# A change to a kernel

A Trainium2 kernel in Tile. Each change is traced through the code before it is run; then its result is given, and at the end why.

## The inputs

From the reference program:

~~~python
D_MODEL = 2048
BATCH = 1
SEQ = 256
DEPTH = 2
CHUNK = 64
N_GROUPS = 4
W_G = D_MODEL // N_GROUPS
D_MIX = N_GROUPS * W_G
GMLP_BLOCK = 128
GMLP_HEADS = 4
GMLP_HEAD_DIM = W_G // GMLP_HEADS
MLA_NOPE = 128
MLA_ROPE = 64
MLA_V = 128
MLA_HEADS = W_G // MLA_V
Q_LORA = 3 * D_MODEL // 16
KV_LORA = D_MODEL // 8
ROPE_THETA = 10000.0
Q_BLOCK = 128
SCONV_K = 3
CONF_K = 31
D_FF = 11 * D_MODEL // 4
FFN_K = 3
LN_EPS = 1e-5
RMS_EPS = 1e-6
ALPHA = (2.0 * DEPTH) ** 0.25
BETA = (8.0 * DEPTH) ** -0.25
IN_WIDTHS = (2 * W_G, Q_LORA, KV_LORA, MLA_ROPE, W_G, W_G, W_G, 2 * W_G)
IN_COLS = sum(IN_WIDTHS)
IN_SPLITS = tuple(sum(IN_WIDTHS[:i + 1]) for i in range(len(IN_WIDTHS) - 1))
kernel_name = "hybrid_headgroup_streaming_encoder"
_drawn_inputs = setup_inputs
def setup_inputs(seed: int = 0) -> dict:
    key = jax.random.key(seed)
    ks = jax.random.split(key, 32)
    L = DEPTH
    def nrm(k, shape, scale):
        return jax.random.normal(k, shape, jnp.float32) * scale
    return {
        "x": nrm(ks[0], (BATCH, SEQ, D_MODEL), 1.0),
        "c": nrm(ks[1], (BATCH, D_MODEL), 1.0),
        "w_mod": nrm(ks[2], (L, D_MODEL, 6 * D_MODEL), 0.5 * D_MODEL ** -0.5),
        "b_mod": nrm(ks[3], (L, 6 * D_MODEL), 0.01),
        "w_in": nrm(ks[4], (L, D_MODEL, IN_COLS), D_MODEL ** -0.5),
        "gmlp_ln_g": 1.0 + nrm(ks[5], (L, W_G), 0.02),
        "gmlp_ln_b": nrm(ks[6], (L, W_G), 0.02),
        "gmlp_w_s": nrm(ks[7], (L, GMLP_HEADS, GMLP_BLOCK, GMLP_BLOCK), GMLP_BLOCK ** -0.5),
        "gmlp_b_s": nrm(ks[8], (L, GMLP_HEADS, GMLP_BLOCK), 0.02),
        "mla_q_norm": 1.0 + nrm(ks[9], (L, Q_LORA), 0.02),
        "mla_w_uq": nrm(ks[10], (L, Q_LORA, MLA_HEADS * (MLA_NOPE + MLA_ROPE)), Q_LORA ** -0.5),
        "mla_kv_norm": 1.0 + nrm(ks[11], (L, KV_LORA), 0.02),
        "mla_w_ukv": nrm(ks[12], (L, KV_LORA, MLA_HEADS * (MLA_NOPE + MLA_V)), KV_LORA ** -0.5),
        "sconv_w": nrm(ks[13], (L, SCONV_K, W_G), SCONV_K ** -0.5),
        "conf_w_dw": nrm(ks[14], (L, CONF_K, W_G), CONF_K ** -0.5),
        "conf_b_dw": nrm(ks[15], (L, W_G), 0.02),
        "conf_ln_g": 1.0 + nrm(ks[16], (L, W_G), 0.02),
        "conf_ln_b": nrm(ks[17], (L, W_G), 0.02),
        "w_out": nrm(ks[18], (L, D_MIX, D_MODEL), BETA * D_MIX ** -0.5),
        "post_mix_g": 1.0 + nrm(ks[19], (L, D_MODEL), 0.02),
        "post_mix_b": nrm(ks[20], (L, D_MODEL), 0.02),
        "ffn_w_up": nrm(ks[21], (L, D_MODEL, 2 * D_FF), D_MODEL ** -0.5),
        "ffn_w_conv": nrm(ks[22], (L, FFN_K, D_FF), FFN_K ** -0.5),
        "ffn_b_conv": nrm(ks[23], (L, D_FF), 0.02),
        "ffn_w_down": nrm(ks[24], (L, D_FF, D_MODEL), BETA * D_FF ** -0.5),
        "post_ffn_g": 1.0 + nrm(ks[25], (L, D_MODEL), 0.02),
        "post_ffn_b": nrm(ks[26], (L, D_MODEL), 0.02),
    }
def setup_inputs(seed=0):
    import zlib
    import numpy as np
    out = dict(_drawn_inputs(seed))
    spreads = {}
    factors = {'b_mod': 4.303,
     'gmlp_ln_g': 8.0,
     'gmlp_ln_b': 8.0,
     'gmlp_b_s': 8.0,
     'mla_q_norm': 8.0,
     'mla_kv_norm': 8.0,
     'conf_b_dw': 8.0,
     'conf_ln_g': 8.0,
     'conf_ln_b': 8.0,
     'ffn_b_conv': 7.922}
    for name, (base, spread) in spreads.items():
        noise = np.random.default_rng([zlib.crc32(name.encode()), seed]).standard_normal(out[name].shape)
        drawn = base * np.exp(spread * noise) if base else spread * noise
        out[name] = __import__('jax').numpy.asarray(drawn.astype(out[name].dtype))
    for name, factor in factors.items():
        out[name] = (out[name] * factor).astype(out[name].dtype)
    return out
~~~

## The kernel

This version passes the check below. Parts that the changes do not touch are left out, as marked.

~~~python
from contextlib import ExitStack
import concourse.bass as bass
import concourse.tile as tile
from concourse import mybir
from concourse._compat import with_exitstack
F32 = mybir.dt.float32
F32R = mybir.dt.float32r
AF = mybir.ActivationFunctionType
ALU = mybir.AluOpType
AX = mybir.AxisListType
P = 128
D = 2048
S = 256
DEPTH = 2
W_G = 512
KT = D // P
D_FF = 5632
NF = D_FF // P
Q_LORA = 384
KV_LORA = 256
HEADS = 4
IN_COLS = 4288
C_UV, C_Q, C_SB, C_SC, C_AG = 0, 1024, 1728, 2240, 3264
ALPHA = (2.0 * DEPTH) ** 0.25
LN_EPS = 1e-5
RMS_EPS = 1e-6
ATT_SCALE = 192.0 ** -0.5
NEG = -1e30
SHIFT_M, SCALE_M, GATE_M, SHIFT_F, SCALE_F, GATE_F = range(6)
RATES = [
    dict(B=1.3, attend=1.3, C=1.9, out=1.0, out_next=1.55, out_last=0.0, up=0.7, down=0.7, down_next=0.7, down_last=0.0),
    dict(D=1.0, U=0.0, V=0.0, B=0.0, C=0.0, E=0.9, attend=0.0, out=0.6, out_next=0.6, out_last=0.0, up=0.3, down=0.7, down_next=0.7, down_last=0.0),
]
STEPS = [
    dict(B=1, C=6, out=2, up=2),
    dict(U=7, B=4, C=4, E=8, out=0, up=2),
]
PLAIN_UNITS = 2
MODS_AHEAD = 3
BATCHES = ((0, 4), (4, 4), (8, 4), (12, 4))
FEED_US, BLOCK_US, LEAD_US = 2.7, 0.432, 6.0
UQ_ORDER = [h * 192 + c for h in range(4) for c in range(128)] + [h * 192 + 128 + c for h in range(4) for c in range(64)]
PARAMS = 16 + 2 * (96 + 153 + 176)
class Packed:
    def __init__(self, nc, name, size):
        self.flat = nc.dram_tensor(f"in_{name}_dram", (size,), F32, kind="ExternalInput").ap()
        self.size, self.at, self.plan = size, 0, []
    def take(self, width, cut):
        at = self.at
        self.at += P * width
        assert self.at <= self.size
        self.plan.append((at, width, cut))
        return self.flat[at : at + P * width].rearrange("(p c) -> p c", p=P)
    def array(self, a):
        import numpy as np
        assert self.at == self.size == a.size
        flat = np.empty(self.size, np.float32)
        for at, width, cut in self.plan:
            flat[at : at + P * width] = cut(a).reshape(-1)
        return flat
def rows_of(l, k0, nk, c0, width):
    return lambda a: a[l, k0 * P : (k0 + nk) * P, c0 : c0 + width].reshape(nk, P, width).transpose(1, 0, 2)
@with_exitstack
def encoder_kernel(ctx: ExitStack, tc: tile.TileContext, A: dict, consts: bass.AP, out: bass.AP):
    nc = tc.nc
    pe, act, dve, pool = nc.tensor, nc.scalar, nc.vector, nc.gpsimd
    keep = ctx.enter_context(tc.tile_pool(name="keep", bufs=1))
    rawp = ctx.enter_context(tc.tile_pool(name="rawp", bufs=4))
    splitp = ctx.enter_context(tc.tile_pool(name="splitp", bufs=4))
    tmpp = ctx.enter_context(tc.tile_pool(name="tmpp", bufs=4))
    actp = ctx.enter_context(tc.tile_pool(name="actp", bufs=10))
    slotp = ctx.enter_context(tc.tile_pool(name="slotp", bufs=11))
    smallp = ctx.enter_context(tc.tile_pool(name="smallp", bufs=2))
    accp = ctx.enter_context(tc.tile_pool(name="accp", bufs=6, space=bass.MemoryType.PSUM))
    gatep = ctx.enter_context(tc.tile_pool(name="gatep", bufs=2))
    dramp = ctx.enter_context(tc.tile_pool(name="dramp", bufs=4, space=bass.MemoryType.DRAM))
    msp = ctx.enter_context(tc.tile_pool(name="msp", bufs=2, space=bass.MemoryType.PSUM))
    def raw_tile(name):
        return rawp.tile([P, 2048], F32, tag="raw", name=name)
    def tmp_tile(name):
        return tmpp.tile([P, 512], F32, tag="tmp", name=name)
    def ms_tile(name):
        return msp.tile([P, 512], F32, tag="ms", name=name)
    def acc_tile(name):
        return accp.tile([P, 512], F32, tag="acc", name=name)
    def mm(o, lhsT, rhs, start, stop):
        pe.matmul(o, lhsT, rhs, start=start, stop=stop, skip_group_check=True)
    def ident_act(o, i, scale, bias):
        return act.activation(out=o, in_=i, func=AF.Identity, scale=scale, bias=bias)
    def slot(name, dtype=F32):
        return slotp.tile([P, 1024], dtype, tag="slot", name=name)
    cst = keep.tile([P, 1024], F32, name="cst")
    nc.sync.dma_start(out=cst[:, 0:128], in_=consts[:, 0:128])
    ident = cst[:, 0:128]
    rot = cst[:, 128:256]
# ... lines 96 to 99 left out
    ones_r = keep.tile([P, P], F32R, name="ones")
    ones = ones_r.bitcast(F32)
    pool.memset(ones, 1.0)
    mhalf = keep.tile([P, 4], F32, name="mhalf")
    pool.memset(mhalf, -0.5)
    rms_eps = keep.tile([P, 2], F32, name="rms_eps")
    pool.memset(rms_eps[:, 0:1], RMS_EPS / ATT_SCALE**2)
    pool.memset(rms_eps[:, 1:2], RMS_EPS)
    def power(o, i):
        return pool.tensor_tensor(out=o, in0=i, in1=mhalf[:, : i.shape[1]], op=ALU.pow)
    X = []
    for t in range(2):
        x_t = keep.tile([P, D], F32, name=f"x{t}")
        X.append(x_t)
    par = keep.tile([P, -(-PARAMS // 16) * 16], F32, name="par")
    nc.sync.dma_start(out=par[:, 0:112], in_=A["params"][:, 0:112])
    crow = raw_tile("crow")
    nc.sync.dma_start(out=crow[0:1, :], in_=A["c"])
    for t in range(2):
        nc.sync.dma_start(out=X[t], in_=A["x"][0, t * P : (t + 1) * P, :])
    crep = keep.tile([P, D], F32, name="crep")
    for i in range(4):
        ps = acc_tile("ps_c")
        mm(ps, ones[0:1, :], crow[0:1, i * 512 : (i + 1) * 512], True, True)
        act.activation(out=crep[:, i * 512 : (i + 1) * 512], in_=ps, func=AF.Silu)
    at = [16 + l * 425 for l in range(DEPTH)]
    bcol = [par[:, at[l] : at[l] + 96] for l in range(DEPTH)]
    PM = [par[:, at[l] + 96 : at[l] + 249] for l in range(DEPTH)]
    PF = [par[:, at[l] + 249 : at[l] + 425] for l in range(DEPTH)]
    def plus_one(l, *ms):
        for m in ms:
            b = bcol[l][:, m * KT : (m + 1) * KT]
            dve.tensor_scalar(out=b, in0=b, scalar1=1.0, scalar2=None, op0=ALU.add)
    plus_one(0, SCALE_M)
    def rest_of_constants():
        nc.sync.dma_start(out=par[:, 112:PARAMS], in_=A["params"][:, 112:PARAMS])
        nc.sync.dma_start(out=cst[:, 128:1024], in_=consts[:, 128:1024])
        plus_one(0, SCALE_F, GATE_M, GATE_F)
        plus_one(1, SCALE_M, SCALE_F, GATE_M, GATE_F)
    MOD = {}
# ... lines 140 to 142 left out
    def mod_block(l, m, kt, col):
        raw = raw_tile("wmod")
        c0 = m * D + kt * P
        nc.sync.dma_start(out=raw, in_=A["w_mod"].take(D, lambda a: a[l, :, c0 : c0 + P].T))
        i = dve.scalar_tensor_tensor(
            out=raw, in0=raw, scalar=1.0, in1=crep, op0=ALU.mult, op1=ALU.mult, accum_out=col
        )
        held(i, "mod")
        return i
    GATE = {}
    closed = []
    GATES = [(l, m) for l in range(DEPTH) for m in (GATE_M, GATE_F)]
    chores = []
    def chore():
        if chores and chores[0]():
            chores.pop(0)
    def mod_stream(order):
        for l, m in order:
            yield from column_steps(l, m)
        while chores:
            yield
            chore()
    def column_steps(l, m):
        sums = keep.tile([P, KT], F32, name=f"sums_{l}_{m}")
        for kt in range(KT):
            last_step[0] = mod_block(l, m, kt, sums[:, kt : kt + 1]).ins.name
            if kt == KT - 1:
                cols = keep.tile([P, KT], F32, name=f"mod_{l}_{m}")
# ... lines 171 to 177 left out
    def gate_rows(l, m, cols):
        line = dramp.tile([KT, P], F32, name=f"line_{l}_{m}")
        def turn():
            if pace["phase"] == "up":
                return False
            ps = ms_tile("ps_gate")
            pe.transpose(ps[0:KT, 0:P], cols, ident)
            rows = keep.tile([KT, P], F32, tag="rows", name=f"rows_{l}_{m}")
            act.copy(rows, ps[0:KT, 0:P])
            nc.scalar.dma_start(out=line, in_=rows)
            return True
        def spread():
            if GATES.index((l, m)) > len(closed) + 1:
                return False
            g = gatep.tile([P, D], F32, tag="gate", name=f"gate_{l}_{m}")
            nc.sync.dma_start(out=g, in_=line.rearrange("k c -> (k c)").partition_broadcast(P))
            GATE[(l, m)] = g
            return True
# ... lines 196 to 201 left out
    def phase(l, name):
        pace["phase"] = name
        pace["rate"] = RATES[l][name]
    def pump():
        pace["credit"] += pace["rate"]
        while pace["credit"] >= 1.0:
            pace["credit"] -= 1.0
            next(mods, None)
    def need(l, m):
        rows = m in (GATE_M, GATE_F)
        while (l, m) not in GATE if rows else (l, m, KT - 1) not in MOD:
            if rows and (l, m, KT - 1) in MOD:
                before = len(chores)
                chore()
                assert len(chores) < before
            else:
                assert next(mods, "end") != "end"
# ... lines 219 to 221 left out
    def flush():
        while pending:
            pending.pop(0)()
    def drain_background():
        while background:
            background.pop(0)()
    def stream(load, products, bg=0):
        item = load()
        flush()
        pending.append(lambda: products(item))
        pump()
        for _ in range(min(bg, len(background))):
            background.pop(0)()
    hold = {"cast": [None, 0], "split": [None, 0], "mod": [None, 0]}
    def held(i, kind):
        name, n = hold[kind]
        if n > 0:
            hold[kind][1] = n - 1
            tc.add_manual_dep(i.ins, name, order_dep, reason="the norm is what the next products wait for")
    exact_turn = [0]
    def weights(w, k0, nk, c0, width, exact=False, spare=0):
        w, l = w
        n = nk * width
        if exact:
            parts, per = [], min(nk, max(1, 1024 // width))
            for k in range(0, nk, per):
                if spare:
                    r = slot("wexact")
                else:
                    tag = ("whi", "wlo")[exact_turn[0] % 2]
                    exact_turn[0] += 1
                    r = splitp.tile([P, 1024], F32, tag=tag, name="wexact")
# ... lines 254 to 258 left out
        raw = raw_tile("wraw")
# ... lines 260 to 262 left out
        for k in range(0, nk, per):
# ... lines 264 to 266 left out
            else:
                hi = splitp.tile([P, 1024], F32R, tag="whi", name="whi")
                lo = splitp.tile([P, 1024], F32R, tag="wlo", name="wlo")
# ... lines 270 to 276 left out
    def act_pair(name):
        both = actp.tile([P, 4 * S], F32R, tag="act", name=name).rearrange("p (k h t) -> p k h t", k=2, h=2)
        return [both[:, :, 0, :], both[:, :, 1, :], both]
    hT = []
    def new_hT():
        hT[:] = [act_pair("hT") for _ in range(KT // 2)]
    def split(dst, src):
        hi, lo = dst[:2]
        act.copy(hi, src)
        dve.tensor_tensor(out=lo, in0=src, in1=hi.bitcast(F32), op=ALU.subtract)
    def group(w, c0, width, name, then, ntm=0, nk=2, hF=None, bg=0, spare=0):
        ncm = (width - 512 * ntm) // P
        box = {}
        def products(item, u):
# ... lines 291 to 309 left out
            for k, (hi, lo) in enumerate(item):
                kt = u * nk + k
                st, sp = kt == 0, kt == KT - 1
                for i in range(ntm):
                    off = slice(ncm * P + i * 512, ncm * P + (i + 1) * 512)
                    for t in range(2):
# ... lines 316 to 319 left out
                        else:
# ... lines 321 to 323 left out
                            mm(o, xl, hi[:, off], False, sp)
        def load(u, spare=spare):
            return weights(w, u * nk, nk, c0, width, hF is not None, spare if u == 0 else 0)
        def end():
            then(box["c"], box["t"])
        return KT // nk, load, products, end, bg
    def group2(w, c0, name, then, bg=0, spare=0, apart=False):
        nk = 4
        box = {}
        def products(item, u):
# ... lines 334 to 349 left out
            for part in (range(0, 2), range(2, 4)):
                for k, (hi, lo) in enumerate(item):
                    kt = u * nk + k
                    both = box["h"][kt // 2][2][:, kt % 2, :, :]
                    for i in part:
# ... lines 355 to 357 left out
                        mm(o[:, :S], lo[:, off], both[:, 0, :], False, kt == KT - 1)
        def load(u):
            return weights(w, u * nk, nk, c0, 512, False, spare if u == 0 else 0)
        return KT // nk, load, products, lambda: then(box["c"]), bg
    def latent_group(w, c0, name, then, hF=None, bg=0):
        nk = 2
        box = {}
        def products(item, u):
# ... lines 366 to 369 left out
            for k, (hi, lo) in enumerate(item):
                kt = u * nk + k
                st, sp = kt == 0, kt == KT - 1
                for t in range(2):
# ... lines 374 to 384 left out
                    for o, c in outs:
                        mm(o, xl, hi[:, c], False, sp)
        def load(u):
            return weights(w, u * nk, nk, c0, 704, hF is not None)
        return KT // nk, load, products, lambda: then(box["wide"], box["narrow"]), bg
# ... lines 390 to 394 left out
        def products(t):
            ps = acc_tile(f"first{t}")
            made = []
            for kt in range(KT):
                i = pe.matmul(
                    ps, hN[kt // 4][:, kt % 4, t * P : (t + 1) * P], parts[kt],
                    start=kt == 0, stop=kt == KT - 1, skip_group_check=True,
                )
                made.append(i.ins.name)
            pending.append(lambda: then(t, ps))
            return made
# ... lines 406 to 409 left out
    def run(g, ahead=0):
        units, load, products, end, bg = g
        loaded = []
        def get(u):
            while len(loaded) < min(u + 1 + (ahead if u > 0 else 0), units):
                loaded.append(load(len(loaded)))
            return loaded[u]
        for u in range(units):
            stream(lambda: get(u), lambda item, u=u: products(item, u), bg)
            pending.extend(postponed)
            postponed.clear()
        pending.append(end)
    last_norm, last_power = [None, None], [None]
    def rstd_of(stats, name, want_nmr):
        mv = smallp.tile([P, 2], F32, tag="mv", name=f"mv_{name}", bufs=4)
        dve.bn_aggr(out=mv, in_=stats)
        r = smallp.tile([P, 2], F32, tag="rs", name=f"rs_{name}", bufs=4)
        dve.tensor_scalar(out=r[:, 0:1], in0=mv[:, 1:2], scalar1=LN_EPS, scalar2=None, op0=ALU.add)
        last_power[0] = power(r[:, 0:1], r[:, 0:1])
        if want_nmr:
            last_norm[0] = dve.scalar_tensor_tensor(
                out=r[:, 1:2], in0=mv[:, 0:1], scalar=-1.0, in1=r[:, 0:1], op0=ALU.mult, op1=ALU.mult
            )
        return mv, r
    def new_stats(name):
        return smallp.tile([P, 4, 6], F32, tag="stats", name=f"st_{name}", bufs=4)
    turned = {}
    def to_hN(t, q, r, l, m_shift, m_scale, after=None):
        xn = tmp_tile("xn")
        i = ident_act(xn, X[t][:, q * 512 : (q + 1) * 512], r[:, 0:1], r[:, 1:2])
        if t == 0 and q >= 2:
            tc.add_manual_dep(i.ins, turned[q - 2], order_dep, reason="the first blocks' products come first")
        ps = ms_tile("ps_xT")
        for j in range(4):
            i = pe.transpose(ps[:, j * P : (j + 1) * P], xn[:, j * P : (j + 1) * P], ident)
            if after is not None:
                tc.add_manual_dep(i.ins, after, order_dep, reason="the other tile's products come first")
# ... lines 447 to 456 left out
    CHUNKS = ((0, 1024), (1024, 512), (1536, 512))
    def out_proj(l, stage, w, src, order, gate_of, name, post_g, post_b, before, then, plain=(), bg=0):
        nkt = len(order)
# ... lines 460 to 481 left out
        def finish(t, p, q):
            cols = slice(q * 512, (q + 1) * 512)
            y = tmp_tile("yg")
            dve.tensor_tensor(out=y, in0=p, in1=box["gate"][:, cols], op=ALU.mult)
            dve.scalar_tensor_tensor(
                out=X[t][:, cols], in0=X[t][:, cols], scalar=ALPHA, in1=y, op0=ALU.mult, op1=ALU.add
            )
            dve.bn_stats(out=stats[t][:, q, :], in_=X[t][:, cols])
        def gains():
# ... lines 491 to 496 left out
            if then is not None:
                part = smallp.tile([P, 8], F32, tag="offs", name=f"offs_{name}")
# ... lines 499 to 509 left out
        def norm(t):
            gb = box["gb"]
            mv, r = rstd_of(stats[t], f"{name}p{t}", False)
            if then is not None:
                junk = acc_tile("junk")
                sums = smallp.tile([P, 16], F32, tag="sums", name=f"sums_{name}{t}")
                mean, below, early = sums[:, 10:11], sums[:, 11:12], sums[:, 12:13]
                about = smallp.tile([P, 1], F32, tag="about", name=f"about_{name}{t}")
# ... lines 518 to 546 left out
            if then is not None:
# ... lines 548 to 556 left out
                r2 = smallp.tile([P, 2], F32, tag="rs", name=f"rs_{name}r{t}", bufs=4)
# ... lines 558 to 563 left out
        for c0, width in CHUNKS:
# ... lines 565 to 567 left out
            state = {"tail": []}
            def load(u, c0=c0, width=width, nk=nk, units=units, last=last):
                item = load_unit(u, c0, width, nk, units, last)
                if last and u == units - 1:
                    gains()
                return item
# ... lines 574 to 593 left out
            def unit(item, u, state=state, c0=c0, width=width, nk=nk, last=last, units=units):
                if u == 0:
                    state["ps"] = [
                        [acc_tile(f"{name}_{c0}{t}{i}") for i in range(width // 512)] for t in range(2)
                    ]
                if last and u >= units - 4:
                    state["tail"].append((item, u))
                    return
                for t in range(2):
                    products(t, item, state["ps"], u, nk)
# ... lines 604 to 631 left out
    def mixers(l, w_in, Y, hF=None, first_mod=None, quarter=None):
        pm = PM[l]
        CW = lambda k, j: pm[:, k * 4 + j : k * 4 + j + 1]
        QG = lambda j: pm[:, 124 + j : 125 + j]
        KVG = lambda j: pm[:, 127 + j : 128 + j]
        SW = lambda k, j: pm[:, 129 + k * 4 + j : 130 + k * 4 + j]
        CB = lambda j: pm[:, 141 + j : 142 + j]
        CG = lambda j: pm[:, 145 + j : 146 + j]
        CLB = lambda j: pm[:, 149 + j : 150 + j]
        attended, stepped, scales = [], [], []
        def more_mods():
            pace["credit"] += RATES[l]["attend"]
            rate, pace["rate"] = pace["rate"], 0.0
            pump()
            pace["rate"] = rate
        def mix_d(cps, _):
            glu = slot("gluD").rearrange("p (j s) -> p j s", j=4)
            for b in range(2):
                sg = tmp_tile("sg")
                act.activation(out=sg, in_=cps[2 + b], func=AF.Sigmoid)
                dve.tensor_tensor(
                    out=glu[:, 2 * b : 2 * b + 2, :],
                    in0=cps[b].rearrange("p (j s) -> p j s", j=2),
                    in1=sg.rearrange("p (j s) -> p j s", j=2),
                    op=ALU.mult,
                )
            conv_d(glu)
        def joined(cps):
            for b in range(2):
                t = tmp_tile("second").rearrange("p (j s) -> p j s", j=2)
                for i in range(2):
                    act.copy(t[:, i, :], cps[2 * b + i][:, S:])
                    dve.tensor_tensor(out=t[:, i, :], in0=cps[2 * b + i][:, :S], in1=t[:, i, :], op=ALU.add)
                yield b, t
        def gated_d(cps):
            Y["glu"] = slot("gluD").rearrange("p (j s) -> p j s", j=4)
            for b, t in joined(cps):
                act.activation(out=Y["glu"][:, 2 * b : 2 * b + 2, :], in_=t, func=AF.Sigmoid)
        def valued_d(cps):
            glu = Y.pop("glu")
            for b, t in joined(cps):
                g = glu[:, 2 * b : 2 * b + 2, :]
                dve.tensor_tensor(out=g, in0=g, in1=t, op=ALU.mult)
            conv_d(glu)
        def conv_d(glu):
            yd = slot("convD").rearrange("p (j s) -> p j s", j=4)
            def tap(j, k):
                if k == 30:
                    ident_act(yd[:, j, :], glu[:, j, :], CW(30, j), CB(j))
                else:
# ... lines 682 to 689 left out
                    if scales:
                        tc.add_manual_dep(i.ins, scales.pop(), data_dep, reason="the power's operands share a port with this")
            scaled = []
            def taps(k):
# ... lines 694 to 697 left out
                if len(scaled) < 4:
                    scaled.append(actp.tile([P, 1024], F32, tag="act", name="scaled").rearrange("p (j s) -> p j s", j=4))
                t, n = scaled[(29 - k) % 4], S - 30 + k
                for j in range(4):
                    i = act.activation(out=t[:, j, :n], in_=glu[:, j, :n], func=AF.Copy, scale=CW(k, j))
                    if attended:
                        tc.add_manual_dep(i.ins, attended[0], order_dep, reason="the latents come first")
# ... lines 705 to 719 left out
        def norm_d(yd):
            box = {}
            def mean():
                Y["d"] = slot("yd").rearrange("p (j s) -> p j s", j=4)
                box["mean"] = ms_tile("ps_mean")
                for j in range(4):
                    mm(box["mean"][:, :S], ones, yd[:, j, :], j == 0, j == 3)
            def centred():
                for j in range(4):
                    dve.scalar_tensor_tensor(
                        out=yd[:, j, :], in0=box["mean"][:, :S], scalar=-1.0 / W_G, in1=yd[:, j, :],
                        op0=ALU.mult, op1=ALU.add,
                    )
                box["sq"] = [tmp_tile("sqD0"), tmp_tile("sqD1")]
                for b in range(2):
                    act.activation(
                        out=box["sq"][b].rearrange("p (j s) -> p j s", j=2), in_=yd[:, 2 * b : 2 * b + 2, :], func=AF.Square
                    )
            def variance():
                ps = box["var"] = ms_tile("ps_var")
                for t in range(2):
                    for j in range(4):
                        o = (j % 2) * S + t * P
                        mm(ps[:, t : t + 1], box["sq"][j // 2][:, o : o + P], ones[:, 0:1], j == 0, j == 3)
            def deviation():
                rd = smallp.tile([P, 4], F32, tag="rd", name="rd")
                dve.tensor_scalar(
                    out=rd[:, 0:2], in0=box["var"][:, 0:2], scalar1=1.0 / W_G, scalar2=LN_EPS, op0=ALU.mult, op1=ALU.add
                )
                power(rd[:, 2:4], rd[:, 0:2])
                dg = tmp_tile("dgD")
                for t in range(2):
                    dve.tensor_scalar(
                        out=dg[:, t * P : (t + 1) * P], in0=ident, scalar1=rd[:, 2 + t : 3 + t], scalar2=None, op0=ALU.mult
                    )
                box["dg"] = dg
            def spread():
                box["r"] = ms_tile("ps_rD")
                mm(box["r"][:, :S], ones, box["dg"][:, :S], True, True)
            def scaled():
                for j in range(4):
                    dve.tensor_tensor(out=yd[:, j, :], in0=yd[:, j, :], in1=box["r"][:, :S], op=ALU.mult)
                for j in range(4):
                    act.activation(out=Y["d"][:, j, :], in_=yd[:, j, :], func=AF.Silu, scale=CG(j), bias=CLB(j))
            return [mean, centred, variance, deviation, spread, scaled]
        def mix_u(cps, _):
            Y["a"] = slot("ya").rearrange("p (j s) -> p j s", j=4)
            for b in range(2):
                act.activation(
                    out=Y["a"][:, 2 * b : 2 * b + 2, :],
                    in_=cps[b].rearrange("p (j s) -> p j s", j=2),
                    func=AF.Gelu_apprx_tanh,
                )
        def joined_u(cps):
            Y["a"] = slot("ya").rearrange("p (j s) -> p j s", j=4)
            for b, t in joined(cps):
                act.activation(out=Y["a"][:, 2 * b : 2 * b + 2, :], in_=t, func=AF.Gelu_apprx_tanh)
        def gelu_v(t, ps):
            if t == 0:
                Y["v"] = slot("va").rearrange("p (t c) -> p t c", t=2)
            act.activation(out=Y["v"][:, t, :], in_=ps, func=AF.Gelu_apprx_tanh)
        def mix_v():
# ... lines 782 to 786 left out
            for t in range(2):
                st = smallp.tile([P, 1, 6], F32, tag="stA", name="stA")
# ... lines 789 to 818 left out
        def mix_b(wide, narrow):
            if hF is None:
                wq0, wq1, wkv = raw_tile("wq0"), raw_tile("wq1"), raw_tile("wkv")
                WQ = [wq0[:, 0:768], wq0[:, 768:1536], wq1[:, 0:768]]
                WKV = [wkv[:, 0:1024], wkv[:, 1024:2048]]
            else:
                WQ = [actp.tile([P, 1024], F32, tag="act", name=f"wq{j}")[:, 0:768] for j in range(3)]
                WKV = [actp.tile([P, 1024], F32, tag="act", name=f"wkv{j}") for j in range(2)]
# ... lines 827 to 840 left out
            ss = smallp.tile([P, 8], F32, tag="rr", name="ss")
            rr = smallp.tile([P, 8], F32, tag="rr", name="rr")
            def square(at, junk, ps, n):
                act.activation(out=junk, in_=ps, func=AF.Square, scale=float(n) ** -0.5, accum_out=ss[:, at : at + 1])
            for t in range(2):
# ... lines 846 to 857 left out
            def step():
                for _ in steps:
                    if hF is not None:
                        postponed.append(step)
                        return
            postponed.append(step)
        def attend(WQ, WKV, lat, q01, rr):
            qg = slot("qg")[:, :768].rearrange("p (j s) -> p j s", j=3)
            kvr = slot("kvr")[:, :768].rearrange("p (j s) -> p j s", j=3)
            def behind(i):
                if stepped:
                    tc.add_manual_dep(i.ins, stepped[0], order_dep, reason="these steps' weights land before the latents turn")
            def turn(ps, o, parts):
                for t in range(2):
                    n = parts[t].shape[1]
                    pe.transpose(ps[0:n, o + t * P : o + (t + 1) * P], parts[t], ident)
                return ps[:, o : o + S]
# ... lines 875 to 942 left out
            def softmax(blk, g):
# ... lines 944 to 952 left out
                sm = smallp.tile([P, 16], F32, tag="sm", name="sm", bufs=3)
# ... lines 954 to 984 left out
            def turned(pt, blk, g):
                ps = ms_tile("ps_pT")
                for i in range(4):
                    pe.transpose(ps[:, i * P : (i + 1) * P], pt[:, i * P : (i + 1) * P], ident)
                if blk == 0:
                    dve.tensor_copy(pT0[:, :, 0:P], ps.rearrange("p (h s) -> p h s", h=4))
                else:
                    p4 = ps.rearrange("p (h k s) -> p h k s", h=2, k=2)
                    dve.tensor_copy(pT0[:, 2 * g : 2 * g + 2, P : 2 * P], p4[:, :, 0, :])
                    dve.tensor_copy(pT1[:, 2 * g : 2 * g + 2, :], p4[:, :, 1, :])
# ... lines 995 to 1005 left out
            yield
            Y["b"] = slot("yb").rearrange("p (j s) -> p j s", j=4)
            for b in range(2):
                ps = ms_tile("ps_o")
                for hh in range(2):
# ... lines 1011 to 1013 left out
                    mm(o[:, P : 2 * P], vv[:, 1, h * P : (h + 1) * P], pT1[:, h, :], False, True)
                act.copy(Y["b"][:, 2 * b : 2 * b + 2, :], ps.rearrange("p (j s) -> p j s", j=2))
        def mix_c(cps, _):
            ch = slot("chC").rearrange("p (j s) -> p j s", j=4)
            for b in range(2):
                sc = tmp_tile("sc")
                act.copy(sc, cps[b])
                dve.tensor_tensor(
                    out=ch[:, 2 * b : 2 * b + 2, :],
                    in0=cps[2 + b].rearrange("p (j s) -> p j s", j=2),
                    in1=sc.rearrange("p (j s) -> p j s", j=2),
                    op=ALU.mult,
                )
            conv_c(ch)
        def first_c(cps):
            Y["ch"] = slot("chC").rearrange("p (j s) -> p j s", j=4)
            for i in range(4):
                ch = Y["ch"][:, i, :]
                act.copy(ch, cps[i][:, S:])
                dve.tensor_tensor(out=ch, in0=cps[i][:, :S], in1=ch, op=ALU.add)
        def second_c(cps):
            ch = Y.pop("ch")
            for b, t in joined(cps):
                c = ch[:, 2 * b : 2 * b + 2, :]
                dve.tensor_tensor(out=c, in0=c, in1=t, op=ALU.mult)
            conv_c(ch)
        def conv_c(ch):
            yc = Y["c"] = slot("yc").rearrange("p (j s) -> p j s", j=4)
            for j in range(4):
                act.activation(out=yc[:, j, :], in_=ch[:, j, :], func=AF.Copy, scale=SW(2, j))
# ... lines 1044 to 1052 left out
        def mix_e(cps, _):
            yc = Y["c"]
            for b in range(2):
                dve.tensor_tensor(
                    out=yc[:, 2 * b : 2 * b + 2, :],
                    in0=yc[:, 2 * b : 2 * b + 2, :],
                    in1=cps[b].rearrange("p (j s) -> p j s", j=2),
                    op=ALU.mult,
                )
        def joined_e(cps):
            for b, t in joined(cps):
                c = Y["c"][:, 2 * b : 2 * b + 2, :]
                dve.tensor_tensor(out=c, in0=c, in1=t, op=ALU.mult)
        if hF is not None:
            return by_blocks(l, w_in, hF, first_mod, quarter, mix_d, mix_u, gelu_v, mix_v, mix_b, mix_c, mix_e)
        phase(l, "V")
        first_group(w_in, C_UV + 512, gelu_v)
        phase(l, "D")
        run(group2(w_in, C_AG + 512, f"Dg{l}", gated_d, apart=True))
        run(group2(w_in, C_AG, f"Da{l}", valued_d, apart=True))
        def mix_uv(cps):
            joined_u(cps)
            mix_v()
        phase(l, "U")
        run(group2(w_in, C_UV, f"U{l}", mix_uv, bg=STEPS[l]["U"], apart=True))
        phase(l, "B")
        run(latent_group(w_in, C_Q, f"B{l}", mix_b, bg=STEPS[l]["B"]))
        phase(l, "C")
        run(group2(w_in, C_SC, f"Cc{l}", first_c, bg=STEPS[l]["C"], apart=True))
        run(group2(w_in, C_SC + 512, f"Ch{l}", second_c, bg=STEPS[l]["C"], apart=True))
        phase(l, "E")
        run(group2(w_in, C_SB, f"E{l}", joined_e, bg=STEPS[l]["E"], apart=True))
        drain_background()
    def by_blocks(l, w_in, hF, first_mod, quarter, mix_d, mix_u, gelu_v, mix_v, mix_b, mix_c, mix_e):
        hf = lambda kt: hF[kt // 4][:, kt % 4, :]
        accD = [acc_tile(f"D{l}_c{i}") for i in range(4)]
        accU = [acc_tile(f"U{l}_c{i}") for i in range(2)]
        parts = {"V": [], "E": []}
        blocks = [lambda kt=kt, m=m: first_mod(kt, m) for kt in range(KT) for m in (SHIFT_M, SCALE_M)]
        at = {"mods": 0, "dma": 10.0, "dve": 15.0, "pe": 0.0}
        ready = {}
        def mods_for(kt):
            while at["mods"] < len(blocks) and (
                at["mods"] < 2 * (kt + 1) or at["pe"] - at["dma"] > LEAD_US
            ):
                modulated = blocks[at["mods"]]()
                at["dma"] += FEED_US
                at["dve"] = max(at["dve"], at["dma"] + 1.6) + 2.4
                ready[at["mods"] // 2] = at["dve"] + 1.0
                at["mods"] += 1
                if at["mods"] in (2, 4, 6):
                    quarter(at["mods"] // 2, modulated)
                if at["mods"] == 8:
                    rest_of_constants()
        def load(kt, nk, c0, width):
            mods_for(kt + nk - 1)
            got = weights(w_in, kt, nk, c0, width, True)
            at["dma"] += FEED_US * nk * width / 2048
            at["pe"] = max(at["pe"], at["dma"] + 1.6, ready[kt + nk - 1]) + nk * width / P * BLOCK_US
            return [w for w, _ in got]
        def channels(ps, kt, w, start, stop):
            for i in range(w.shape[1] // P):
                o = ps[i // 2][:, (i % 2) * S : (i % 2 + 1) * S]
                mm(o, w[:, i * P : (i + 1) * P], hf(kt), start and i % 2 == 0, stop)
        def keep_part(g, ps):
            if len(parts[g]) < len(BATCHES) - 1:
                both = actp.tile([P, 1024], F32, tag="act", name=f"part{g}")
                for i in range(2):
                    act.copy(both[:, i * 512 : (i + 1) * 512], ps[i])
                parts[g].append(both)
            else:
                parts[g].append(ps)
        def total(g):
            *sums, ps = parts[g]
            for other in sums[1:]:
                dve.tensor_tensor(out=sums[0], in0=sums[0], in1=other, op=ALU.add)
            halves = [sums[0][:, i * 512 : (i + 1) * 512] for i in range(2)]
            for i in range(2):
                dve.tensor_tensor(out=halves[i], in0=ps[i], in1=halves[i], op=ALU.add)
            return halves
        quarter(0, None)
        mods_for(0)
        for k0, nkt in BATCHES:
            accV = [ms_tile(f"V{l}_{t}") for t in range(2)]
            for kt in range(k0, k0 + nkt):
                d, uv = load(kt, 1, C_AG, 1024)[0], load(kt, 1, C_UV, 1024)[0]
                def product_v(kt=kt, uv=uv):
                    for t in range(2):
                        mm(accV[t], hf(kt)[:, t * P : (t + 1) * P], uv[:, 512:], kt == k0, kt == k0 + nkt - 1)
                def product_du(kt=kt, d=d, uv=uv):
                    channels(accD, kt, d, kt == 0, kt == KT - 1)
                    channels(accU, kt, uv[:, :512], kt == 0, kt == KT - 1)
                for product in (product_v, product_du) if kt == k0 + nkt - 1 else (product_du, product_v):
                    product()
            keep_part("V", accV)
            if k0 + nkt == KT:
                mix_d(accD, None)
                mix_u(accU, None)
                for t, v in enumerate(total("V")):
                    gelu_v(t, v)
            es = []
            for kt in range(k0, k0 + nkt, 2):
                es.extend(load(kt, 2, C_SB, 512))
            accE = [ms_tile(f"E{l}_{i}") for i in range(2)]
            for kt, w in enumerate(es, k0):
                channels(accE, kt, w, kt == k0, kt == k0 + nkt - 1)
            keep_part("E", accE)
        sumE = total("E")
        postponed.append(mix_v)
        phase(l, "B")
        run(latent_group(w_in, C_Q, f"B{l}", mix_b, hF=hf, bg=STEPS[l]["B"]))
        phase(l, "C")
        def mix_ce(cps, tps):
            mix_c(cps, tps)
            mix_e(sumE, None)
        run(group(w_in, C_SC, 1024, f"C{l}", mix_ce, hF=hf, bg=STEPS[l]["C"]), 2)
    def ffn_up(l, G):
        pf = PF[l]
        w = (A["ffn_w_up"], l)
        col = lambda k, j: pf[:, k * NF + j : k * NF + j + 1]
        for c0 in range(0, D_FF, 512):
            gi, j0 = c0 // 512, c0 // P
            def second(cps):
                out = []
                for b in range(2):
                    t = tmp_tile("second").rearrange("p (j s) -> p j s", j=2)
                    for i in range(2):
                        act.copy(t[:, i, :], cps[2 * b + i][:, S:])
                        out.append(t[:, i, :])
                return out
            def gated(cps, j0=j0):
                G.append(slot("g").rearrange("p (j s) -> p j s", j=4))
                for i, t in enumerate(second(cps)):
                    dve.tensor_tensor(out=G[j0 // 4][:, i, :], in0=cps[i][:, :S], in1=t, op=ALU.add)
                for i in range(4):
                    background.append(lambda j=j0 + i: gate_conv(j))
            def gated_first(t, ps):
                if t == 0:
                    G.append(slot("g").rearrange("p (j s) -> p j s", j=4))
                rows = tmp_tile("gt")
                act.copy(rows, ps)
                pt = ms_tile("ps_gT")
                for j in range(4):
                    pe.transpose(pt[:, j * P : (j + 1) * P], rows[:, j * P : (j + 1) * P], ident)
                dve.tensor_copy(G[0][:, :, t * P : (t + 1) * P], pt.rearrange("p (j s) -> p j s", j=4))
                if t == 1:
                    for i in range(4):
                        background.append(lambda j=i: gate_conv(j))
            def gate_conv(j):
                x = G[j // 4][:, j % 4, :]
                u = tmp_tile("u")[:, :S]
                ident_act(u, x, col(2, j), col(3, j))
                for k, sh in ((1, 1), (0, 2)):
                    dve.scalar_tensor_tensor(
                        out=u[:, sh:], in0=x[:, : S - sh], scalar=col(k, j), in1=u[:, sh:], op0=ALU.mult, op1=ALU.add
                    )
                act.activation(out=x, in_=u, func=AF.Silu)
            def valued(cps, j0=j0):
                drain_background()
                for i, t in enumerate(second(cps)):
                    dve.tensor_tensor(out=t, in0=cps[i][:, :S], in1=t, op=ALU.add)
                    g = G[j0 // 4][:, i, :]
                    dve.tensor_tensor(out=g, in0=g, in1=t, op=ALU.mult)
            if gi == 0:
                first_group(w, c0, gated_first)
            else:
                run(group2(w, c0, f"g{l}{gi}", gated))
            run(group2(w, D_FF + c0, f"v{l}{gi}", valued, bg=STEPS[l]["up"]))
    def normed_T(hF):
        mvs, rs = [], []
        for t in range(2):
            st = new_stats(f"in{t}")
            for c in range(4):
                dve.bn_stats(out=st[:, c, :], in_=X[t][:, c * 512 : (c + 1) * 512])
            mv, r = rstd_of(st, f"in{t}", False)
            mvs.append(mv)
            rs.append(r)
        powers = last_power[0].ins.name
        spare = acc_tile("spare")
        def warm(i, n):
            for _ in range(n):
                j = pe.matmul(spare[:, :P], ident, ident, start=True, stop=True, skip_group_check=True)
                tc.add_manual_dep(j.ins, i.ins.name, order_dep, reason="the transposes come first")
        def quarter(q, after):
            for t, (mv, r) in enumerate(zip(mvs, rs)):
                if q == 0:
                    act.activation(out=r[:, 1:2], in_=mv[:, 0:1], func=AF.Copy, scale=-1.0)
                    act.activation(out=r[:, 1:2], in_=r[:, 1:2], func=AF.Copy, scale=r[:, 0:1])
                xn = tmp_tile("xn")
                i = ident_act(xn, X[t][:, q * 512 : (q + 1) * 512], r[:, 0:1], r[:, 1:2])
                if after is not None:
                    tc.add_manual_dep(i.ins, after, order_dep, reason="the first block's products come first")
                ps = ms_tile("ps_xT")
                for j in range(4):
                    i = pe.transpose(ps[:, j * P : (j + 1) * P], xn[:, j * P : (j + 1) * P], ident)
                if q == 0:
                    warm(i, (8, 14)[t])
                dst = hF[q][:, :, t * P : (t + 1) * P]
                act.copy(dst, ps.rearrange("p (j t) -> p j t", j=4))
        return quarter, powers
    def first_mod_of(hF, powers):
        sums = {}
        def block(kt, m):
            if m == SHIFT_M:
                sums[kt] = keep.tile([P, 2], F32, name=f"sums_0_{kt}")
            i = mod_block(0, m, kt, sums[kt][:, m : m + 1])
            if m == SHIFT_M:
                if kt == 0:
                    tc.add_manual_dep(i.ins, powers, data_dep, reason="the power's operands share a port with this")
                return
            both = keep.tile([P, 2], F32, name=f"mod_0_{kt}")
            bias = bcol[0].rearrange("p (m k) -> p m k", m=6)[:, 0:2, kt]
            dve.tensor_tensor(out=both, in0=sums[kt], in1=bias, op=ALU.add)
            sh, sc = both[:, 0:1], both[:, 1:2]
            h = hF[kt // 4][:, kt % 4, :]
            return ident_act(h, h, sc, sh).ins.name
        return block
    def needs(l, *ms):
        def before():
            for m in ms:
                need(l, m)
        return before
    def modulated(l, m_shift, m_scale):
        made = []
        def then(t, r):
            if t == 0:
                hN[:] = [slot(f"hN{q}").rearrange("p (j s) -> p j s", j=4) for q in range(4)]
            for q in range(4):
                to_hN(t, q, r, l, m_shift, m_scale, made[11 + q] if t == 1 else None)
            made[:] = first[0](t)
            if t == 1:
                for kind, n in (("cast", 4), ("split", 4), ("mod", 6)):
                    hold[kind] = [last_norm[kind == "cast"].ins.name, n]
                first.clear()
                new_hT()
                for kt in range(0, KT, 2):
                    split(hT[kt // 2], hN[kt // 4][:, kt % 4 : kt % 4 + 2, :])
        return then
    def gate(l, m):
        def make():
            need(l, m)
            return GATE[(l, m)]
        return make
    for l in range(DEPTH):
        Y = {}
        if l == 0:
            hF = [slot(f"hF{q}").rearrange("p (j s) -> p j s", j=4) for q in range(4)]
            quarter, powers = normed_T(hF)
            mixers(l, (A["w_in"], l), Y, hF, first_mod_of(hF, powers), quarter)
        else:
            mixers(l, (A["w_in"], l), Y)
        phase(l, "out")
        out_proj(
            l,
            "out",
            (A["w_out"], l),
            lambda i, Y=Y: Y["abcd"[i]],
            list(range(KT)),
            gate(l, GATE_M),
            f"o{l}",
# ... lines 1313 to 1315 left out
            modulated(l, SHIFT_F, SCALE_F),
            plain=(1024, 1536) if l == 0 else (),
            bg=STEPS[l]["out"],
        )
        phase(l, "up")
        G = []
        ffn_up(l, G)
        phase(l, "down")
        out_proj(
# ... lines 1325 to 1332 left out
            A["post_ffn_b"][l],
            needs(l + 1, SHIFT_M, SCALE_M) if l + 1 < DEPTH else None,
            modulated(l + 1, SHIFT_M, SCALE_M) if l + 1 < DEPTH else None,
        )
    flush()
_PLAIN = ["x", "c", "post_mix_g", "post_mix_b", "post_ffn_g", "post_ffn_b"]
_PACKED = ["w_mod", "w_in", "w_out", "ffn_w_up", "ffn_w_down", "mla_w_uq", "mla_w_ukv"]
def _params(v):
    import numpy as np
    cols = lambda a: a.reshape(-1, P).T
    parts = [cols(v["c"])]
    for l in range(DEPTH):
        for name in (
            "b_mod", "conf_w_dw", "mla_q_norm", "mla_kv_norm", "sconv_w", "conf_b_dw",
            "conf_ln_g", "conf_ln_b", "ffn_w_conv", "ffn_b_conv",
        ):
            parts.append(cols(v[name][l]))
    return np.ascontiguousarray(np.concatenate(parts, axis=1))
def _gmlp(v):
    import numpy as np
    w = np.transpose(v["gmlp_w_s"], (0, 3, 1, 2)).reshape(DEPTH, P, W_G)
    rows = [v["gmlp_ln_g"], v["gmlp_ln_b"], v["gmlp_b_s"].reshape(DEPTH, W_G)]
    rows = [np.broadcast_to(r[:, None, :], (DEPTH, P, W_G)) for r in rows]
    return np.ascontiguousarray(np.concatenate([w] + rows, axis=2))
def _constants():
# ... lines 1358 to 1375 left out
    c[:, 512:768] = np.tile(np.cos(ang.astype(np.float64)), (4, 1)).astype(np.float32)
    c[:, 768:1024] = np.tile(np.sin(ang.astype(np.float64)), (4, 1)).astype(np.float32)
    return c
def build(inputs):
    import numpy as np
    import concourse.bacc as bacc
    nc = bacc.Bacc("TRN2", target_bir_lowering=False, num_devices=1)
    v = {name: np.asarray(a, dtype=np.float32) for name, a in inputs.items()}
    arrays, A = {}, {}
    direct = {name: v[name] for name in _PLAIN}
    direct.update(params=_params(v), gmlp=_gmlp(v), consts=_constants())
    for name, a in direct.items():
        a = np.ascontiguousarray(a)
        arrays[f"in_{name}_dram"] = a
        A[name] = nc.dram_tensor(f"in_{name}_dram", a.shape, F32, kind="ExternalInput").ap()
    for name in _PACKED:
        A[name] = Packed(nc, name, v[name].size)
    consts = A["consts"]
    out = nc.dram_tensor("out_0_dram", (1, S, D), F32, kind="ExternalOutput").ap()
    with tile.TileContext(nc) as tc:
        encoder_kernel(tc, A, consts, out)
    for name in _PACKED:
        arrays[f"in_{name}_dram"] = A[name].array(v[name])
    return nc, arrays
def kernel(**inputs):
    from concourse.bass_utils import run_bass_kernel_spmd
    nc, arrays = build(inputs)
    r = run_bass_kernel_spmd(nc, [arrays], core_ids=[0])
    return r.results[0]["out_0_dram"]
~~~

## The check

Each version is built for the chip and then run in the instruction-level simulator with its race detector on. The run must end, and the outputs must be finite and agree with the reference within bounds. A version can fail by a data race, a semaphore race, a deadlock, NaN or inf, wrong values, a read of memory that it has not written, or a refusal by the build. The simulator fills memory that was never written with NaN and refuses most reads of bytes that still belong to an earlier tile. Tile gives a tile its slot at its first write; tiles of one tag take their slots in the order in which the code first writes them, while other ready work may be reordered; a deadlock over slots is found when the kernel is built.

## Change 1, to the kernel above

~~~diff
--- before.py
+++ after.py
@@ -38,7 +38,7 @@
 PLAIN_UNITS = 2
 MODS_AHEAD = 3
 BATCHES = ((0, 4), (4, 4), (8, 4), (12, 4))
-FEED_US, BLOCK_US, LEAD_US = 2.7, 0.432, 6.0
+FEED_US, BLOCK_US, SPLIT_US, LEAD_US = 2.7, 0.432, 0.35, 6.0
 UQ_ORDER = [h * 192 + c for h in range(4) for c in range(128)] + [h * 192 + 128 + c for h in range(4) for c in range(64)]
 PARAMS = 16 + 2 * (96 + 153 + 176)
 class Packed:
@@ -1110,6 +1110,24 @@
             at["dma"] += FEED_US * nk * width / 2048
             at["pe"] = max(at["pe"], at["dma"] + 1.6, ready[kt + nk - 1]) + nk * width / P * BLOCK_US
             return [w for w, _ in got]
+        halves = {}
+        def load_split(kt):
+            at["dma"] += FEED_US / 2
+            at["pe"] = max(at["pe"], at["dma"] + 3.0, ready[kt]) + 8 * SPLIT_US
+            tag = ("whi", "wlo")[exact_turn[0] % 2]
+            exact_turn[0] += 1
+            lo = splitp.tile([P, 1024], F32R, tag=tag, name="wuv")
+            raw = lo.bitcast(F32)
+            w, l = w_in
+            nc.sync.dma_start(out=raw, in_=w.take(1024, rows_of(l, kt, 1, C_UV, 1024)))
+            hi = slot("whi_uv", F32R)
+            act.copy(hi, raw)
+            dve.tensor_tensor(out=lo, in0=raw, in1=hi.bitcast(F32), op=ALU.subtract)
+            if kt % 2 == 0:
+                halves["h"] = act_pair("h")
+            h = [x[:, kt % 2, :] for x in halves["h"][:2]]
+            split(h, hf(kt))
+            return hi, lo, h
         def channels(ps, kt, w, start, stop):
             for i in range(w.shape[1] // P):
                 o = ps[i // 2][:, (i % 2) * S : (i % 2 + 1) * S]
@@ -1135,15 +1153,22 @@
         for k0, nkt in BATCHES:
             accV = [ms_tile(f"V{l}_{t}") for t in range(2)]
             for kt in range(k0, k0 + nkt):
-                d, uv = load(kt, 1, C_AG, 1024)[0], load(kt, 1, C_UV, 1024)[0]
-                def product_v(kt=kt, uv=uv):
-                    for t in range(2):
-                        mm(accV[t], hf(kt)[:, t * P : (t + 1) * P], uv[:, 512:], kt == k0, kt == k0 + nkt - 1)
-                def product_du(kt=kt, d=d, uv=uv):
-                    channels(accD, kt, d, kt == 0, kt == KT - 1)
-                    channels(accU, kt, uv[:, :512], kt == 0, kt == KT - 1)
-                for product in (product_v, product_du) if kt == k0 + nkt - 1 else (product_du, product_v):
-                    product()
+                d = load(kt, 1, C_AG, 1024)[0]
+                hi, lo, (xh, xl) = load_split(kt)
+                channels(accD, kt, d, kt == 0, kt == KT - 1)
+                st, sp = kt == k0, kt == k0 + nkt - 1
+                for t in range(2):
+                    tok = slice(t * P, (t + 1) * P)
+                    mm(accV[t], xh[:, tok], hi[:, 512:], st, False)
+                    mm(accV[t], xh[:, tok], lo[:, 512:], False, False)
+                    mm(accV[t], xl[:, tok], hi[:, 512:], False, sp)
+                st, sp = kt == 0, kt == KT - 1
+                for i in range(4):
+                    o = accU[i // 2][:, (i % 2) * S : (i % 2 + 1) * S]
+                    off = slice(i * P, (i + 1) * P)
+                    mm(o, hi[:, off], xh, st and i % 2 == 0, False)
+                    mm(o, hi[:, off], xl, False, False)
+                    mm(o, lo[:, off], xh, False, sp)
             keep_part("V", accV)
             if k0 + nkt == KT:
                 mix_d(accD, None)
~~~

### Trace

1. The diff, hunk by hunk.
   - The constants line adds `SPLIT_US = 0.35`, a Python number.
   - The second hunk adds `halves = {}` and `load_split(kt)`. It uses one `splitp` tile of tag `whi` or `wlo` (F32R, 1024 columns), one `slotp` tile of tag `slot` (F32R), one `actp` tile of tag `act` per two `kt`, and one DMA of `[128, 1024]` from `w_in`.
   - The third hunk replaces the second `load` with `load_split`, deletes `product_v` and `product_du`, and issues three F32R matmuls per output into `accV` (tag `ms`) and `accU` (tag `acc`). `accD` still takes the F32 `channels`.

2. Packed weights: do bytes and order still match? `take` advances `at` by `P * width` and records the cut, and `array` replays the plan in trace order. The removed load covered row block kt, columns C_UV to C_UV+1023. The new line is `w.take(1024, rows_of(l, kt, 1, C_UV, 1024))`, the same columns and size, so `self.at == self.size` is undisturbed. `rows_of` yields shape (128, 1, 1024), and its flattening is partition-major, as the `(p c) -> p c` view reads it. `w, l = w_in` binds both names locally, so no late binding reaches the cut.

3. Names. `total` assigns its own `halves`, so it does not disturb the outer dict. `halves["h"]` is written whenever kt is even; batches start at 0, 4, 8 and 12, so trip 0 writes it and trip 1 reads it at index 1. The loop variables `hi`, `lo`, `xh`, `xl`, `st`, `sp` are captured by no later closure printed here.

4. Is `hf(kt)` modulated before `split(h, hf(kt))` reads it? `load(kt, 1, C_AG, 1024)` runs first and calls `mods_for(kt)`, whose loop continues while `at["mods"] < 2 * (kt + 1)`. At kt=0 that is 2 blocks, already traced before the loop; at kt=7 it is 16; at kt=15 it is 32. Block 2kt+1 issues `ident_act(h, h, sc, sh)`, so the write precedes the split in the trace and Tile orders it. `ready[kt]` is set by the same blocks, so no key is missing. The transposes for `hF[1]`, `hF[2]`, `hF[3]` are traced at counts 2, 4, 6, well before blocks 8, 16, 24 need them.

5. The in-place weight split. The DMA fills `raw = lo.bitcast(F32)`; `act.copy(hi, raw)` writes the rounded value; then `dve.tensor_tensor(out=lo, in0=raw, in1=hi.bitcast(F32), op=ALU.subtract)` overwrites `lo` with the remainder. Could the subtract overtake the copy? The copy reads bytes the subtract writes, and the subtract reads `hi`, so it waits on both counts. Output and `in0` overlap exactly. The Trainium skill's warning on overlapping operands concerns partial overlap in single-source two-port modes; this is a two-tensor instruction, which has no such mode. Both inputs start at partition 0, so the quadrant warning does not apply.

6. Is `lo` legal as an F32R operand, given that a DMA wrote its bytes as F32 first? The last writer before any matmul is the VectorE subtract with an F32R output, and `hi` comes from ScalarE with an F32R output. `ones_r` likewise has its bytes written through an F32 bitcast, but no printed line multiplies it as F32R, so that example does not settle the point. A check that looked at every writer of the tile rather than the last could object. No printed line shows such a check; this remains a small build risk.

7. Activation halves. `act_pair` gives `[128, 2, 256]` views for hi and lo, and `x[:, kt % 2, :]` is `[128, 256]`, the shape of `hf(kt)`. At kt=0 the copy writes columns 0:256 and the subtract 256:512; at kt=1, 512:768 and 768:1024. Matmuls of trip kt read only index kt % 2, written in that same trip. Nothing unwritten is read.

8. Tag `act`, 10 buffers: can it jam? The kept parts are three for V and three for E, so at most 6 stay live before `total`. Each `h` tile is released by trip 2n+1's matmuls, which need no later `act` tile. In batch 12 the six parts and two `h` tiles make 8. Later `scaled`, `wq` and `wkv` tiles come after them, when the `h` tiles can be released. The split lines of `conv_d` and `mix_b` are partly left out, but their requests are unchanged and the `h` tiles wait on none of them.

9. Tag `slot`, 11 buffers. `hF` holds 4, leaving 7 for `whi_uv`. Each one is freed by its own trip's matmuls on `accV` and `accU`. `gluD`, `ya` and `va` are first written after trip 15, so no `whi_uv` queues behind a tile that waits for it. Tags `whi` and `wlo` have 4 each; D and UV alternate as before, since `load_split` advances `exact_turn` once like the exact load it replaces, assuming the partly omitted `weights` makes one part for 1024 columns, as `per = 1` implies. All tile widths exist already, so SBUF does not grow.

10. Tag `ms`, 2 buffers, is tighter. Trip 0 first writes both `accV` tiles; trips 1 and 2 trace `quarter(2)` and `quarter(3)`, whose `ps_xT` wait for them. Does an `accV` product of trips 1 to 3 need those transposes? They read `hf(1)` to `hf(3)`, all in `hF[0]`, filled by `quarter(0)`. So `accV` ends, `keep_part` copies it, and the transposes follow; `accE` comes after. The four `xn` tiles waiting there fit `tmpp`'s four, and no D, U or V step of batch 0 asks for a tmp tile. The changed estimate in `at["pe"]` can only move mod blocks earlier or later; even if `quarter(2)` moved before trip 0's products, its tiles would finish first without needing `accV`.

11. PSUM flags. Each `accV[t]` owns a bank: start is true on its first matmul at k0 = 0, 4, 8, 12, and stop on the third matmul of the batch's last trip. For `accU`, i=0 starts bank 0 with `st and i % 2 == 0`. The two following matmuls of i=0 accumulate columns 0:256; i=1 finds clear bits at 256:512 and overwrites, then adds. i=2 and 3 repeat that in the other bank. No second start clears a half-filled neighbour, and trips 1 to 15 carry no start. The Trainium skill's PSUM page allows this: one `first_mm` per bank, with disjoint columns.

12. Values. `hi·xh + lo·xh + hi·xl` drops only lo·xl. For V, stationary `xh[:, tok]` is 128×128 and moving `hi[:, 512:]` is 128×512, giving tokens by channels as before; for U, `hi[:, off]` against `xh` gives channels by tokens. The dropped term is second order in the rounding, and layer 1's U group accumulates on the same scheme's pairs.

13. Removed order. The last trip of a batch used to run V before D and U, to free `accV` sooner. That was timing only: `keep_part("V", accV)` reads after all products, and its wait comes from the tile's accesses.

14. Weighing. No race, jam or wrong index was found. The riskiest new access is the in-place `lo`, closed by the subtract's dependence on the copy through both `raw` and `hi`; the leftover doubt is a build check on F32R producers, with tolerance behind it. The forecast is that the version should pass.

Verdict before the run: it passes the check (chance of passing: 77 in 100).

### Result

The version deadlocked.

~~~text
DeadlockException: Deadlock detected!
Tile ps_xT_267 (needed by I-268, InstMatmult from kernel.py::1272) is waiting for a slot of tag 'ms' of pool 'msp' (bufs=2); all of that tag's slots are held by V0_0_217, V0_1_218.
Tile wuv_478 (needed by I-479, InstDMACopy from kernel.py::1122) is waiting for a slot of tag 'wlo' of pool 'splitp' (bufs=4); all of that tag's slots are held by wexact_447, wuv_283, wuv_344, wuv_399.
Tile wexact_775 (needed by I-776, InstDMACopy from kernel.py::255) is waiting for a slot of tag 'whi' of pool 'splitp' (bufs=4); all of that tag's slots are held by wexact_439, wexact_651, wexact_688, wexact_730.
Tile wmod_2078 (needed by I-2079, InstDMACopy from kernel.py::146) is waiting for a slot of tag 'raw' of pool 'rawp' (bufs=4); all of that tag's slots are held by gmlp_1140, wraw_1962, wraw_1995, wraw_2041.
If the tiles on a line above must be live at the same time, raise bufs= for their tag or give some of them another tag.
  line 1427, in kernel: nc, arrays = build(inputs)
  line 1420, in build: with tile.TileContext(nc) as tc:
~~~

## Trying a fix

The first line says that ps_xT_267 waits for one of the two ms slots, both held by V0_0_217 and V0_1_218. Recounting instructions puts ps_xT_267 in `quarter(2)`, traced by trip 1's `mods_for(1)`. Its copy is the first write of `hF[2]`, tag slot. The changed line `hi = slot("whi_uv", F32R)` uses that tag, and trip 1's first write follows `hF[2]` in code order, so it queues behind it whatever slots are free. Trip 1's V products need this `hi`; V0 needs those products; `ps_xT` needs V0's banks. The circle closes. wuv_283, wuv_344 and wuv_399, trips 1 to 3, therefore stay held on the wlo line; the whi and raw lines look like its backlog. A repair must take `hi` from a tag with no `quarter` tile ahead of it. Tag act has none, the same tile size and ten buffers.

~~~diff
--- before.py
+++ after.py
@@ -1121,5 +1121,5 @@
             w, l = w_in
             nc.sync.dma_start(out=raw, in_=w.take(1024, rows_of(l, kt, 1, C_UV, 1024)))
-            hi = slot("whi_uv", F32R)
+            hi = actp.tile([P, 1024], F32R, tag="act", name="whi_uv")
             act.copy(hi, raw)
             dve.tensor_tensor(out=lo, in0=raw, in1=hi.bitcast(F32), op=ALU.subtract)
~~~

In batch 0 only `h` and `whi_uv` precede the V part in tag act, and none waits for a transpose of `quarter(2)` or `quarter(3)`, so V0 can finish and free its banks. The new load falls on act: six kept parts at most leave four buffers for `h` and `whi_uv`, each freed by its trips' products. No pool grows. Left-out act requests after trip 15 and the untested F32R values remain as risks, but the forecast is a pass. Chance of passing: 84 in 100.

The patched version was refused by the build.

~~~text
DOES NOT COMPILE: [INTERNAL_ERROR] [NCC_INLA001] Unhandled exception with message: === BIR verification failed ===
Reason: Instruction output is consumed by FP32r matmult I-238 but is not rounded to FP32r
Instruction: I-222
Opcode: DMACopy
Instruction Source: (DMACopy: I-222)Source Kernel "build:"File "kernel.py",line 1122
Output index: 0
Argument AP:
Access Pattern: [[1024,128],[1,1024]]
Offset: 0
Memory Location: {wuv_221}@SB<0,100992>(128x4096)#Internal DebugInfo: <wuv_221||[128, 1024]>
[cut]
~~~

### A second try, on top of the first

The run shows the slot circle gone; a second fault that it hid now shows, the one step 6 of the trace held to be a small build risk. I-222 is the DMACopy of line 1122 into wuv_221, trip 0's `lo` seen through `raw = lo.bitcast(F32)`. The build finds an FP32r matmult, I-238, consuming that location and refuses the DMA as a writer that does not round, although the VectorE subtract later overwrites the bytes as F32R. The rest of the message is cut. Every writer of the F32R weight tile must therefore round. The DMA needs its own F32 tile, from which ScalarE writes `hi` and VectorE writes `lo`. `raw_tile` supplies one without enlarging a pool. `hi` and both activation halves are written only as F32R, so they need no such change.

~~~diff
--- before.py
+++ after.py
@@ -1118,5 +1118,5 @@
             exact_turn[0] += 1
             lo = splitp.tile([P, 1024], F32R, tag=tag, name="wuv")
-            raw = lo.bitcast(F32)
+            raw = raw_tile("wuv_raw")[:, :1024]
             w, l = w_in
             nc.sync.dma_start(out=raw, in_=w.take(1024, rows_of(l, kt, 1, C_UV, 1024)))
~~~

The DMA now writes a plain F32 tile, and only rounding instructions write `lo` and `hi`. The new load is one use of tag raw per trip, among four buffers. It is released by the copy and the subtract, which wait only for slots that earlier trips free; `wmod` tiles are released without any transpose, so no circle through ms returns. Space is unchanged. Numerical agreement is still unseen, but three products per weight should hold, so a pass is likely. Chance of passing: 86 in 100.

The patched version passed the check.

The runs confirm both cures: the first patch ended the deadlock, and the second met the build's FP32r rule. The `raw_tile` hunk was not tested alone, and the patched version was not run on a chip. The circle is cured, not silenced. The first try's "A repair must" is too strict: another tag for `hi` is one way, and tracing the first writes of `hF[2]` and `hF[3]` before those of trip 0's `accV` would also open the circle. The patch gives up the in-place subtract and some room in tags `act` and `raw`. The last forecast's "which wait only for slots" is false: the copy and the subtract also wait for the DMA's data.

## Why change 1 failed

The rule for slots is the check's text: a tile takes its slot at its first write, and tiles of one tag are first written in code order. A free slot does not let a later tile pass an earlier one whose first write is stuck. Before the change, `product_v` read `uv` from `splitp`, so no `slot` tile that the products of trips 1 to 3 need was claimed behind `hF[2]` or `hF[3]`.

The second rule comes from the build's message: what a DMA from a kernel input writes for an FP32r matmult must be rounded to FP32r. The build applied it to the DMA although a later rounding write covers the same bytes. Before the change the UV weights were F32 tiles for F32 products, so their DMA fell under no such rule.

On a chip. The build stops while the instructions are being ordered, so no program exists and nothing reaches a chip.

The trace in hindsight. Step 9 went wrong: "`hF` holds 4, leaving 7 for `whi_uv`" and "no `whi_uv` queues behind a tile that waits for it". It counted all four `hF` tiles as holding slots from their `slot(...)` call, but `hF[2]` and `hF[3]` are first written by `quarter(2)` and `quarter(3)`, inside the loop. Only later tiles such as `gluD` were compared for order.

Step 10 saw that `ps_xT` waits for `accV`, then asked only which `hF` tile the products read. The V products also read `hi`, whose slot claim follows `hF[2]`'s in code order from trip 1 on, so the step's "So `accV` ends" is false. Joining that to the calls at `at["mods"] in (2, 4, 6)` would have closed the circle before the run.

Step 6 asked the right question about the DMA's F32 write and left it as "a small build risk"; the first try's run showed that the build does look at that writer. Step 14's "No race, jam or wrong index was found" falls with step 9.

To carry over. When a loop gains a tile of a shared tag, list that tag's first writes in code order, including tiles made earlier but first written inside the loop. Check that no such first write waits on a product that needs a tile of that tag first written after it. Where a tile is multiplied as F32R, let no plain F32 DMA from a kernel input write it, even if a later instruction rounds the same bytes; give that DMA its own F32 tile.
